# A change to a kernel

A Trainium2 kernel in Tile for eight cores. Each change is traced through the code before it is run; then its result is given, and at the end why.

## The inputs

From the reference program:

~~~python
D_MODEL = 1024
BATCH = 1
SEQ = 1024
DEPTH = 1
GRID_W = 64
CTX_LEN = 256
SSD_HEADS = 16
SSD_HEAD_DIM = 64
SSD_INNER = SSD_HEADS * SSD_HEAD_DIM
SSD_GROUPS = 2
SSD_STATE = 128
SSD_CONV = 5
SSD_CHUNK = 128
SSD_XBC = SSD_INNER + 2 * SSD_GROUPS * SSD_STATE
SSD_COLS = SSD_XBC + 2 * SSD_HEADS
FFT_GROUPS = 4
FFT_GROUP_DIM = 128
FFT_WIDTH = FFT_GROUPS * FFT_GROUP_DIM
GMLP_GROUPS = 4
GMLP_GROUP_DIM = 128
GMLP_WIDTH = GMLP_GROUPS * GMLP_GROUP_DIM
GMLP_CHUNK = 128
N_BRANCH = 3
D_FF = 2816
FFN_CONV = 3
EPS = 1e-6
OFF_DT = SSD_XBC
OFF_Z = SSD_COLS
OFF_FFT = OFF_Z + SSD_INNER
OFF_GMLP = OFF_FFT + FFT_WIDTH
OFF_GATE = OFF_GMLP + 2 * GMLP_WIDTH
IN_COLS = OFF_GATE + N_BRANCH * D_MODEL
IN_SPLIT = (OFF_DT, OFF_Z, OFF_FFT, OFF_GMLP, OFF_GATE)
kernel_name = "hybrid_ssd_fnet_gmlp_convffn_dit"
_first_inputs = setup_float32
_narrow_inputs = setup_float32
~~~

The reference program's inputs, by name, type and shape, before any split over the cores:

~~~text
x: bfloat16 [1, 1024, 1024]
c: bfloat16 [1, 1024]
ctx: bfloat16 [1, 256, 1024]
c_ctx: bfloat16 [1024]
w_mod: bfloat16 [1, 1024, 6144]
b_mod: bfloat16 [1, 6144]
norm1_w: bfloat16 [1, 1024]
w_in: bfloat16 [1, 1024, 7200]
ssd_conv_w: bfloat16 [1, 5, 1536]
ssd_conv_b: bfloat16 [1, 1536]
ssd_a_log: bfloat16 [1, 2, 16]
ssd_dt_bias: bfloat16 [1, 2, 16]
ssd_d: bfloat16 [1, 16]
ssd_norm_w: bfloat16 [1, 1024]
gmlp_w_s: bfloat16 [1, 4, 128, 128]
gmlp_b_s: bfloat16 [1, 4, 128]
w_ssd_o: bfloat16 [1, 1024, 1024]
w_fft_o: bfloat16 [1, 512, 1024]
w_gmlp_o: bfloat16 [1, 512, 1024]
w_out: bfloat16 [1, 1024, 1024]
norm2_w: bfloat16 [1, 1024]
ffn_w_up: bfloat16 [1, 1024, 5632]
ffn_conv_w: bfloat16 [1, 3, 5632]
ffn_conv_b: bfloat16 [1, 5632]
ffn_w_down: bfloat16 [1, 2816, 1024]
final_norm_w: bfloat16 [1024]
~~~

## The kernel

This version passes the check below. Parts that the changes do not touch are left out, as marked.

~~~python
import math
import numpy as np
import ml_dtypes
from concourse import mybir
import concourse.bass as bass
from concourse.libnrt import CoreAddress
from concourse.replica_groups import get_dma_mask_from_physical, logical_to_physical_core_id
AF = mybir.ActivationFunctionType
OP = mybir.AluOpType
BF = mybir.dt.bfloat16
F32 = mybir.dt.float32
EPS = 1e-6
RG = [list(range(8))]
def input_shard_spec():
    return {}
def _consts():
    i = np.arange(128)
    k, q = i[:, None], i[None, :]
    ident = (k == q)
    cst = np.concatenate([ident, k <= q, k >= q, np.ones((128, 128)), k > q, k < q], axis=1)
    ang = 2 * np.pi * np.outer(i, i) / 128.0
    s = 1.0 / math.sqrt(128.0)
# ... lines 23 to 33 left out
def kernel(tc, ins, outs):
    nc = tc.nc
    V, A, G, T, SY = nc.vector, nc.scalar, nc.gpsimd, nc.tensor, nc.sync
    DEP = mybir.DependencyInfo(mybir.DependencyClass.Sync, mybir.DependencyReason.DATA)
    def gate(load, after):
        if after is not None:
            tc.add_manual_dep(load.ins, after.ins.name, DEP, reason="pace")
        return load
# ... lines 42 to 46 left out
    pida = A.partition_id()
    def mm(out, lhsT, rhs, start, stop):
        return T.matmul(out, lhsT, rhs, start=start, stop=stop)
    with tc.sbuf_pool(name="P", bufs=1) as P, tc.psum_pool(name="PS", bufs=1) as PP:
        def ps(shape, dt=F32):
            return PP.tile(shape, dt, tag="ps", name="ps", bufs=5)
        def pj(shape, dt=F32):
            return PP.tile(shape, dt, tag="pj", name="pj", bufs=3)
        w_in = ins["w_in"][0].rearrange("(k p) c -> p k c", p=128)
        cst = P.tile([128, 6, 128], BF, name="cst")
        x_own = P.tile([128, 1024], BF, name="x_own")
        grecv = P.tile([128, 8, 384], BF, name="grecv")
        fgrecv = [P.tile([128, 8, 64], BF, name="fgrecv%d" % h) for h in range(2)]
        yrecv = P.tile([128, 8, 130], BF, name="yrecv")
        prmA = P.tile([128, 56], F32, name="prmA")
        prm = P.tile([128, 40], F32, name="prm")
        fcp = P.tile([128, 4, 44], F32, name="fcp")
        ab = P.tile([128, 2, 512], F32, name="ab")
        A2 = P.tile([128, 8], F32, name="A2")
        SH2 = P.tile([128, 8], F32, name="SH2")
        g12b = P.tile([128, 2, 1024], BF, name="g12b")
        fnwb = P.tile([128, 1024], BF, name="fnwb")
        ident = cst[:, 0, :]
        mh = P.tile([128, 2], F32, name="mh")
        V.memset(mh[:], -0.5)
        def rsq(ap):
            G.tensor_tensor(ap, ap, mh[:ap.shape[0], 0:ap.shape[1]], OP.pow)
        WA = P.tile([128, 8, 1024], BF, tag="WA", name="wssd")
        WB = P.tile([128, 8, 1024], BF, tag="WB", name="wfg")
        WC = P.tile([128, 8, 1024], BF, tag="WC", name="wout")
        hlT = P.tile([128, 8, 1280], BF, tag="K20b", name="hlT")
        xq = [P.tile([128, 4, 1024], BF, tag="K20a%d" % h, name="xq%d" % h) for h in range(2)]
        xq.append(P.tile([128, 2, 1024], BF, tag="K10", name="xq2"))
        wmod1 = P.tile([128, 8, 256], BF, tag="K4", name="wmod1")
        w_tok = P.tile([128, 8, 768], BF, tag="K12b", name="w_tok")
        S_ctx = tc.sbuf_pool(name="S", bufs=1)
        S = S_ctx.__enter__()
        pre = S.tile([128, 1], F32, name="pre")
# ... lines 85 to 88 left out
        cv = S.tile([128, 2, 8], BF, name="cv")
        A.dma_start(out=cv[:, 0, :], in_=ins["c"][0].rearrange("(p k) -> p k", p=128))
        A.dma_start(out=cv[:, 1, :], in_=ins["c_ctx"].rearrange("(p k) -> p k", p=128))
        cstr = cst_d[:, :].rearrange("p (a b) -> p a b", a=6)
        A.dma_start(out=cst[:, 0, :], in_=cstr[:, 0, :])
        prowA = S.tile([56, 128], BF, name="prowA")
        A.dma_start(out=prowA[0:8, :], in_=ins["norm1_w"][0].rearrange("(a b) -> a b", b=128))
        A.dma_start(out=prowA[8:56, :], in_=ins["b_mod"][0].rearrange("(a b) -> a b", b=128))
# ... lines 97 to 103 left out
        sc = S.tile([128, 8, 2], BF, name="silc")
        A.activation(sc[:].rearrange("p k v -> p v k"), cv[:], AF.Silu)
        sm1i = S.tile([128, 4], F32, name="sm1i")
        sm1 = S.tile([128, 16, 2], F32, name="sm1")
        pm = ps([128, 4])
        for t in range(2):
            for k in range(8):
                mm(pm[:, 2 * t:2 * t + 2], wmod1[:, k, t * 128:(t + 1) * 128], sc[:, k, :], k == 0, k == 7)
        first = V.tensor_copy(sm1i[:], pm[:])
        gate(SY.dma_start(out=xq[2][:], in_=ins["ctx"][0].rearrange("(c p) f -> p c f", p=128)), first)
        w_dt = S.tile([128, 8, 2, 2], BF, name="w_dt")
        for d in range(2):
            SY.dma_start(out=w_dt[:, :, d, :], in_=w_in[:, :, bass.ds(1536 + 16 * d + pid * 2, 2)])
        w_xbc = P.tile([128, 8, 3, 128], BF, tag="wx", name="w_xbc")
        for j in (2, 0, 1):
            SY.dma_start(out=w_xbc[:, :, j, :], in_=w_in[:, :, bass.ds(offs[j], 128)])
        prow = S.tile([40, 128], BF, name="prow")
# ... lines 121 to 128 left out
        hc = S.tile([128, 10], BF, name="hc")
# ... lines 130 to 132 left out
                     in_=ins["ssd_a_log"][0][:, bass.ds(pid * 2, 2)].partition_broadcast(128))
        SY.dma_start(out=hc[:, 8:10], in_=ins["ssd_d"][0][bass.ds(pid * 2, 2)].partition_broadcast(128))
        SY.dma_start(out=cst[:, 1:6, :], in_=cstr[:, 1:6, :])
        w_f = S.tile([128, 8, 128], BF, name="w_f")
        SY.dma_start(out=w_f[:], in_=w_in[:, :, bass.ds(2592 + g4 * 128, 128)])
        dftc = S.tile([128, 128], BF, name="dftc")
        SY.dma_start(out=dftc[:], in_=dft_d[bass.ds(pid, 1), :, :].rearrange("a p c -> (a p) c"))
# ... lines 140 to 142 left out
        SY.dma_start(out=w_tok[:, :, 384:768], in_=w_in[:, :, bass.ds(4128 + pid * 384, 384)])
        with tc.collective(replica_groups=RG, shared_outs=[sm1[:]], sems=1) as cc:
            inc = cc.remote_dma_broadcast_einops(sm1[:].rearrange("p (r t) v -> p r (t v)", r=8), sm1i[:],
                                                 remote_sem=cc.sems[0], repeat="R p f -> S p R f")
            cc.wait_inc(cc.sems[0], inc, acquire=[sm1[:]])
        ptp = pj([128, 56], BF)
        T.transpose(ptp[:], prowA[:], ident[:56, :56])
        V.tensor_copy(prmA[:], ptp[:])
        NW1, BM = 0, 8
        mod1 = S.tile([128, 16, 2], F32, name="mod1")
        A1 = S.tile([128, 8, 2], F32, name="A1")
        with tc.high_priority():
            V.tensor_tensor(mod1[:], sm1[:], prmA[:, BM:BM + 16].unsqueeze(2).to_broadcast([128, 16, 2]), OP.add)
            mod_ready = V.scalar_tensor_tensor(A1[:], mod1[:, 8:16, :], 1.0,
                                   prmA[:, NW1:NW1 + 8].unsqueeze(2).to_broadcast([128, 8, 2]), OP.add, OP.mult)
        ss = S.tile([128, 10], F32, name="ss")
        dgr = S.tile([128, 10, 128], BF, tag="dg", name="dgr")
        def stats(p2):
            for c in (2 * p2, 2 * p2 + 1):
                xc = xq[c // 4][:, c % 4, :]
                if c not in (1, 3, 5):
                    sq = S.tile([128, 1024], BF, tag="sq", name="sq")
                    A.activation(sq[:], xc, AF.Square, accum_out=ss[:, c:c + 1])
                else:
                    sq = S.tile([128, 1024], BF, tag="sqd", name="sqd")
                    V.tensor_tensor_reduce(sq[:], xc, xc, 1.0, 0.0, OP.mult, OP.add, ss[:, c:c + 1])
            sp = ss[:, 2 * p2:2 * p2 + 2]
            gate(V.tensor_scalar(sp, sp, 1.0 / 1024, EPS, OP.mult, OP.add), mod_ready if p2 == 4 else None)
# ... lines 171 to 203 left out
        NW2, SNW, CW, CB, BS = 0, 8, 16, 31, 34
        dg = S.tile([128, 2, 5, 128], BF, tag="dg", name="dg")
# ... lines 206 to 208 left out
        wmod2 = P.tile([128, 8, 512], BF, tag="K10", name="wmod2")
        SY.dma_start(out=x_own[:], in_=ins["x"][0][bass.ds(pid * 128, 128), :])
        gate(SY.dma_start(out=wmod2[:], in_=wm[:, :, bass.ds(2048 + pid * 512, 512)]), None)
        seqA = [P.tile([128, 2, 2, 2, 512], BF, tag="K20a%d" % h, name="seq%d" % h) for h in range(2)]
# ... lines 213 to 215 left out
        wsr = S.tile([128, 128], BF, name="wsr")
        gate(SY.dma_start(out=wsr[:], in_=ins["gmlp_w_s"][0][bass.ds(g4, 1), :, :].rearrange("a q s -> (a q) s")), None)
        frow = [S.tile([88, 128], BF, name="frow%d" % i) for i in range(2)]
# ... lines 219 to 229 left out
        cT = [S.tile([128, 1284], BF, name="cT%d" % j) for j in range(3)]
        def off(c):
            return c * 128 if c < 8 else 1028 + (c - 8) * 128
        for j in (2, 0, 1):
            raw = S.tile([128, 1288], BF, tag="raw", name="raw", bufs=2)
# ... lines 235 to 251 left out
            if j == 2:
                acc = S.tile([128, 1284], F32, tag="acc", name="acc")
# ... lines 254 to 264 left out
        xT, BT, CT = cT
        w_fT = S.tile([128, 8, 128], BF, tag="w_fT", name="w_fT")
# ... lines 267 to 275 left out
        hcf = S.tile([128, 10], F32, name="hcf")
        gate(V.tensor_copy(hcf[:], hc[:]), last_ev)
        eal = S.tile([128, 4], F32, name="eal")
        gate(A.activation(eal[:], hcf[:, 4:8], AF.Exp), last_ev)
        dtv = S.tile([128, 10, 4], F32, name="dtv")
        V.tensor_tensor(dtv[:], pdt[:], hcf[:, 0:4].unsqueeze(1).to_broadcast([128, 10, 4]), OP.add)
        dte = S.tile([128, 10, 4], F32, name="dte")
# ... lines 283 to 285 left out
        dt = S.tile([128, 10, 4], F32, name="dt")
        V.scalar_tensor_tensor(dt[:], dtv[:], 0.0, dte[:], OP.max, OP.add)
        la = S.tile([128, 10, 4], F32, name="la")
        V.scalar_tensor_tensor(la[:], dt[:], -1.0, eal[:].unsqueeze(1).to_broadcast([128, 10, 4]), OP.mult, OP.mult)
        lhl = S.tile([128, 2, 40], BF, name="lhl")
# ... lines 291 to 297 left out
        E = S.tile([128, 5, 10, 4], F32, name="E")
        A.activation(E[:].rearrange("p a c j -> p a (c j)"), pcum[:], AF.Exp)
        Ein = S.tile([128, 8, 4], F32, name="Ein")
        V.tensor_copy(Ein[:, :, 0:2], E[:, 0, 0:8, 0:2])
        V.tensor_copy(Ein[:, :, 2:4], E[:, 1, 0:8, 2:4])
        idD = S.tile([128, 2, 128], BF, name="idD")
        for h in range(2):
            V.tensor_scalar(idD[:, h, :], ident, hcf[:, 8 + h:9 + h], None, OP.mult)
        sm2i = S.tile([128, 8], F32, name="sm2i")
        sm2 = S.tile([128, 32, 2], F32, name="sm2")
# ... lines 308 to 316 left out
        x_tok = S.tile([128, 10, 128], BF, tag="raw", bufs=2, name="x_tok")
        B_tok = S.tile([128, 10, 128], BF, tag="raw", bufs=2, name="B_tok")
# ... lines 319 to 324 left out
        xdt = P.tile([128, 8, 4, 64], BF, tag="K10", name="xdt")
        xw = S.tile([128, 10, 4, 64], BF, name="xw")
        wE = S.tile([128, 10, 4], F32, name="wE")
# ... lines 328 to 330 left out
        for d in range(2):
            V.tensor_tensor(xw[:, :, 2 * d:2 * d + 2, :], xt4,
                            wE[:, :, 2 * d:2 * d + 2].unsqueeze(3).to_broadcast([128, 10, 2, 64]), OP.mult)
        for d in range(2):
            G.tensor_tensor(xdt[:, :, 2 * d:2 * d + 2, :], xt4[:, 0:8],
                            dt[:, 0:8, 2 * d:2 * d + 2].unsqueeze(3).to_broadcast([128, 8, 2, 64]), OP.mult)
        st = S.tile([128, 10, 4, 64], BF, tag="acc", name="st")
        for c2 in range(5):
            pst = ps([128, 2, 256])
            for q in range(2):
                c = 2 * c2 + q
                mm(pst[:, q, :], B_tok[:, c, :], xw[:, c, :, :].rearrange("p a e -> p (a e)"), True, True)
            A.copy(st[:, 2 * c2:2 * c2 + 2, :, :].rearrange("p c a e -> p c (a e)"), pst[:])
        prev = P.tile([128, 8, 4, 64], BF, tag="K4", name="prev")
        for d, eng, order in ((0, V, [8, 9] + list(range(8))), (1, G, [9, 8] + list(range(7, -1, -1)))):
            cur = None
            for n, c in enumerate(order):
                if c < 8:
                    A.copy(prev[:, c, 2 * d:2 * d + 2, :], cur[:])
                if n == 9:
                    break
                nxt = S.tile([128, 2, 64], F32, tag="S%d" % d, name="Sst", bufs=2)
                if n == 0:
                    eng.tensor_copy(nxt[:], st[:, c, 2 * d:2 * d + 2, :])
                elif d == 0:
                    for h in range(2):
                        eng.scalar_tensor_tensor(nxt[:, h, :], cur[:, h, :], E[:, 2, c, 2 * d + h:2 * d + h + 1],
                                                 st[:, c, 2 * d + h, :], OP.mult, OP.add)
                else:
                    eng.tensor_tensor(nxt[:], cur[:], E[:, 2, c, 2 * d:2 * d + 2].unsqueeze(2).to_broadcast([128, 2, 64]), OP.mult)
                    eng.tensor_tensor(nxt[:], nxt[:], st[:, c, 2 * d:2 * d + 2, :], OP.add)
                cur = nxt
        sz = S.tile([128, 8, 128], BF, name="sz")
        uv = S.tile([128, 8, 128], BF, tag="sqd", name="uv")
        Pt = S.tile([128, 8, 128], BF, tag="sq", name="Pt")
        tokmm = []
        for c in range(8):
            pa = pj([128, 384])
            for k in range(8):
                i = mm(pa[:], hlT[:, k, c * 128:(c + 1) * 128], w_tok[:, k, 0:384], k == 0, k == 7)
            tokmm.append(i)
            tz = S.tile([128, 2, 128], F32, tag="tz", name="tz", bufs=2)
            x2 = S.tile([128, 128], F32, tag="x2", name="x2", bufs=2)
            A.copy(Pt[:, c, :], pa[:, 256:384])
            A.activation(tz[:, 0, :], pa[:, 0:128], AF.Tanh, scale=0.5)
            A.activation(x2[:], pa[:, 128:256], AF.Square, scale=math.sqrt(0.044715))
            V.scalar_tensor_tensor(x2[:], x2[:], 1.0, pa[:, 128:256], OP.add, OP.mult)
            A.activation(tz[:, 1, :], x2[:], AF.Tanh, scale=math.sqrt(2 / math.pi))
            V.scalar_tensor_tensor(sz[:, c, :], tz[:, 0, :], 1.0, pa[:, 0:128], OP.add, OP.mult)
            V.scalar_tensor_tensor(uv[:, c, :], tz[:, 1, :], 1.0, pa[:, 128:256], OP.add, OP.mult)
        gsend = P.tile([128, 8, 384], BF, tag="wx", name="gsend")
        gmm = []
        def gate_unit(u):
            j, n = u % 3, u // 3
            pg = pj([128, 512])
            for k in range(8):
                mm(pg[:], w_tok[:, k, 384 + j * 128:384 + (j + 1) * 128], hlT[:, k, n * 512:(n + 1) * 512], k == 0, k == 7)
            A.activation(gsend[:, 4 * n:4 * n + 4, j * 128:(j + 1) * 128], pg[:].rearrange("p (c t) -> p c t", c=4),
                         AF.Tanh, scale=0.5)
        gate_unit(0)
        gate_unit(1)
        mod2 = S.tile([128, 32], F32, name="mod2")
        V.tensor_tensor(mod2[:], sm2[:, :, 0], prmA[:, BM + 16:BM + 48], OP.add)
        V.scalar_tensor_tensor(A2[:], mod2[:, 16:24], 1.0, prm[:, NW2:NW2 + 8], OP.add, OP.mult)
        V.tensor_copy(SH2[:], mod2[:, 8:16])
        for gi, t0 in ((0, 0), (1, 24)):
            for h in range(2):
                gb = S.tile([128, 4, 128], BF, tag="gb", name="gb", bufs=2)
                G.tensor_copy(gb[:], mod2[:, t0 + 4 * h:t0 + 4 * h + 4].unsqueeze(2).to_broadcast([128, 4, 128]))
                pg = pj([128, 4, 128])
                for k in range(4):
                    mm(pg[:, k, :], gb[:, k, :], ident, True, True)
                A.mul(g12b[:, gi, h * 512:(h + 1) * 512], pg[:].rearrange("p a b -> p (a b)"), (0.5, 1.0)[gi])
        for i in range(2):
            pfr = pj([128, 88], BF)
            T.transpose(pfr[:], frow[i][:], ident[:88, :88])
            V.tensor_copy(fcp[:, 2 * i:2 * i + 2, :], pfr[:].rearrange("p (a b) -> p a b", a=2))
        for k in range(8):
            V.tensor_tensor(WC[:, k, :], WC[:, k, :], g12b[:, 0, :], OP.mult)
        ysend = P.tile([128, 8, 130], BF, name="ysend")
        yssq = S.tile([128, 8], F32, name="yssq")
        for c in range(8):
            R = S.tile([128, 2, 2, 128], BF, tag="R", name="R", bufs=3)
            for d in range(2):
                for h in range(2):
                    V.tensor_scalar(R[:, d, h, :], cst[:, 1 + d, :], la[:, c, 2 * d + h:2 * d + h + 1], None, OP.mult)
            pd = ps([128, 2, 256])
            for d in range(2):
                mm(pd[:, d, :], cst[:, 4 + d, :], R[:, d, :, :].rearrange("p h q -> p (h q)"), True, True)
            L = S.tile([128, 2, 2, 128], BF, tag="L", name="L", bufs=3)
            A.activation(L[:].rearrange("p d h q -> p d (h q)"), pd[:], AF.Exp)
            pcb = ps([128, 128])
            o = off(c)
            mm(pcb[:], BT[:, o:o + 128], CT[:, o:o + 128], True, True)
            cbm = S.tile([128, 2, 128], BF, tag="cbm", name="cbm", bufs=2)
            V.tensor_tensor(cbm[:], pcb[:].unsqueeze(1).to_broadcast([128, 2, 128]), cst[:, 1:3, :], OP.mult)
            for h in range(2):
                V.tensor_tensor(L[:, :, h, :], L[:, :, h, :], cbm[:], OP.mult)
            py = ps([128, 384])
            for h in range(2):
                yh = py[:, 64 * h:64 * h + 64]
                mm(yh, idD[:, h, :], x_tok[:, c, 64 * h:64 * h + 64], True, False)
                for d in range(2):
                    mm(yh, L[:, d, h, :], xdt[:, c, 2 * d + h, :], False, d == 1)
            mm(py[:, 128:384], CT[:, o:o + 128], prev[:, c, :, :].rearrange("p a e -> p (a e)"), True, True)
            yo = S.tile([128, 4, 64], F32, tag="yo", name="yo", bufs=2)
            V.tensor_tensor(yo[:], py[:, 128:384].rearrange("p (a e) -> p a e", a=4),
                            Ein[:, c, :].unsqueeze(2).to_broadcast([128, 4, 64]), OP.mult)
            yy = S.tile([128, 128], F32, tag="yy", name="yy", bufs=2)
            V.tensor_tensor(yy[:], yo[:, 0:2, :].rearrange("p a e -> p (a e)"), yo[:, 2:4, :].rearrange("p a e -> p (a e)"), OP.add)
            V.tensor_tensor(yy[:], yy[:], py[:, 0:128], OP.add)
            V.tensor_tensor(ysend[:, c, 0:128], yy[:], sz[:, c, :], OP.mult)
            last_y = A.activation(yy[:], ysend[:, c, 0:128], AF.Square, accum_out=yssq[:, c:c + 1])
            if c == 4:
                mid_y = last_y
            if c in (0, 1, 3, 5):
                gate_unit(2 + (c + 1) // 2)
        V.tensor_copy(ysend[:, :, 128], yssq[:])
        V.tensor_tensor(ysend[:, :, 129], yssq[:], ysend[:, :, 128], OP.subtract)
        fgsend = [S.tile([128, 8, 64], BF, name="fgsend%d" % h) for h in range(2)]
        wsT = S.tile([128, 128], BF, name="wsT")
        pws = pj([128, 128], BF)
        T.transpose(pws[:], wsr[:], ident)
        A.mul(wsT[:], pws[:], 0.25)
        bs = S.tile([128, 1], F32, name="bs")
        V.tensor_scalar(bs[:], prm[:, BS:BS + 1], 0.5, None, OP.mult)
        psg = pj([128, 8, 64])
        mm(psg[:], wsT[:], uv[:, :, 64:128], True, True)
        V.scalar_tensor_tensor(fgsend[1][:], psg[:], bs[:], uv[:, :, 0:64], OP.add, OP.mult)
        Pf = S.tile([128, 2, 4, 128], BF, tag="w_fT", name="Pf")
        V.tensor_tensor(Pf[:, 0, :, :], Pt[:, 0:4, :], Pt[:, 4:8, :], OP.add)
        V.tensor_tensor(Pf[:, 1, :, :], Pt[:, 0:4, :], Pt[:, 4:8, :], OP.subtract)
        yfT = S.tile([64, 512, 2], BF, name="yfT")
        for par in range(2):
            pfy = pj([64, 512])
            n = 0
            for c in range(4):
                for b in range(2):
                    mm(pfy[:], Pf[:, par, c, 64 * b:64 * b + 64], seqA[c // 2][:, c % 2, par, b, :], n == 0, n == 7)
                    n += 1
            A.copy(yfT[:, :, par], pfy[:])
        ptf = pj([128, 8, 64], BF)
        yfv = yfT[:].rearrange("p a b -> p (a b)")
        for c in range(8):
            T.transpose(ptf[:, c, :], yfv[:, c * 128:(c + 1) * 128], ident[:64, :64])
        V.tensor_copy(fgsend[0][:], ptf[:])
        with tc.collective(replica_groups=RG, shared_outs=[grecv[:], yrecv[:], fgrecv[0][:], fgrecv[1][:]], sems=4) as cc:
            legs = [(gsend, grecv), (ysend, yrecv), (fgsend[1], fgrecv[1]), (fgsend[0], fgrecv[0])]
            incs = [cc.remote_dma_broadcast_einops(dst[:], src[:].rearrange("p s f -> p (s f)"),
                                                   remote_sem=sem, rearrange="R p (S f) -> S p R f")
                    for (src, dst), sem in zip(legs, cc.sems)]
            for (_, dst), sem, inc in zip(legs, cc.sems, incs):
                cc.wait_inc(sem, inc, acquire=[dst[:]])
        hot0 = pj([128, 512])
        for i in range(14):
            mm(hot0[:], L[:, 0, 0, :], CT[:, 0:512], True, True)
        yss = P.tile([128, 2], F32, name="yss")
        got_y = V.reduce_sum(yss[:], yrecv[:].rearrange("p (g r) f -> p g r f", g=2)[:, :, :, 128:130], axis=mybir.AxisListType.XY)
        wu = ins["ffn_w_up"][0].rearrange("(k p) (s i c) -> p k s i c", p=128, s=2, c=256)
        wup = [None] * 11
        def load_up(i, view, after):
            wup[i] = view
            for s in range(2):
                gate(SY.dma_start(out=view[:, :, s, :], in_=wu[:, :, s, i, :]), after)
        for n, (tag, cnt) in enumerate((("K20b", 2), ("K12b", 1), ("K20a0", 1), ("K20a1", 1), ("K10", 1))):
            t = P.tile([128, cnt, 8, 2, 256], BF, tag=tag, name="wupk%d" % n)
            for q in range(cnt):
                i = (0, 2, 3, 4, 5)[n] + q
                load_up(i, t[:, q], mid_y if n < 2 else got_y)
        S_ctx.__exit__(None, None, None)
        with tc.sbuf_pool(name="M", bufs=1, reuse_waits="tile") as M:
            for i in range(6, 11):
                t = M.tile([128, 8, 2, 256], BF, tag="wm", bufs=3, name="wupm%d" % i)
                load_up(i, t[:], got_y)
            pre2 = M.tile([128, 1], F32, name="pre2")
            A.activation(pre2[:], yss[:, 0:1], AF.Silu)
            gfl = grecv[:].rearrange("p r f -> p (r f)")
            tb = M.tile([128, 2, 512], F32, name="tb")
            t0 = M.tile([128, 2, 512], F32, name="t0")
            mT = M.tile([128, 8, 128], BF, name="mT")
            def branch(b, w, src, nk, dst):
                for h in range(2):
                    pb = ps([128, 4, 128])
                    for o in range(4):
                        for t in range(nk):
                            mm(pb[:, o, :], w[:, t, (4 * h + o) * 128:(4 * h + o + 1) * 128], src[:, t, :], t == 0, t == nk - 1)
                    g0 = b * 1024 + h * 512
                    V.scalar_tensor_tensor(dst[:, h, :], gfl[:, g0:g0 + 512], 1.0, pb[:].rearrange("p a b -> p (a b)"),
                                           OP.add, OP.mult)
            fT = P.tile([128, 8, 128], BF, name="fT")
            for b in (1, 0):
                ptm = ps([128, 4, 128], BF)
                for t in range(4):
                    T.transpose(ptm[:, t, :], fgrecv[b][:, 2 * t:2 * t + 2, :].rearrange("p a b -> p (a b)"), ident)
                A.copy(fT[:, 4 * b:4 * b + 4, :], ptm[:])
                branch(1 + b, WB[:, 4 * b:4 * b + 4], fT[:, 4 * b:4 * b + 4], 4, (ab, tb)[b])
            for h in range(2):
                G.tensor_tensor(ab[:, h, :], ab[:, h, :], tb[:, h, :], OP.add)
            yn = M.tile([128, 1024], BF, tag="yn", name="yn")
            V.tensor_scalar(yss[:], yss[:], 1.0 / 2048, EPS, OP.mult, OP.add)
            rsq(yss[:])
            for g in range(2):
                V.tensor_scalar(yn[:, g * 512:(g + 1) * 512].rearrange("p (r f) -> p r f", r=4),
                                yrecv[:, 4 * g:4 * g + 4, 0:128], yss[:, g:g + 1], 0.5, OP.mult, OP.mult)
            yT = M.tile([128, 8, 128], BF, name="yT")
            for g in range(2):
                pty = ps([128, 4, 128], BF)
                for t in range(4):
                    T.transpose(pty[:, t, :], yn[:, (4 * g + t) * 128:(4 * g + t + 1) * 128], ident)
                V.tensor_tensor(yT[:, 4 * g:4 * g + 4, :], pty[:],
                                prm[:, SNW + 4 * g:SNW + 4 * g + 4].unsqueeze(2).to_broadcast([128, 4, 128]), OP.mult)
            branch(0, WA, yT, 8, t0)
            for h in range(2):
                V.tensor_tensor(mT[:, 4 * h:4 * h + 4, :].rearrange("p a b -> p (a b)"), t0[:, h, :], ab[:, h, :], OP.add)
            xr = M.tile([128, 1024], F32, name="xr")
            x2sq = M.tile([128, 1024], BF, tag="yn", name="x2sq")
            s2 = M.tile([128, 2], F32, name="s2")
            for h in range(2):
                hs = slice(h * 512, (h + 1) * 512)
                po = ps([128, 512])
                for t in range(8):
                    mm(po[:], mT[:, t, :], WC[:, t, hs], t == 0, t == 7)
                V.tensor_tensor(xr[:, hs], po[:], x_own[:, hs], OP.add)
                A.activation(x2sq[:, hs], xr[:, hs], AF.Square, accum_out=s2[:, h:h + 1])
            r2 = M.tile([128, 1], F32, name="r2")
            hot = ps([128, 512])
            for i in range(14):
                mm(hot[:], mT[:, 0, :], WC[:, 0, 0:512], True, True)
            V.tensor_tensor(r2[:], s2[:, 0:1], s2[:, 1:2], OP.add)
            V.tensor_scalar(r2[:], r2[:], 1.0 / 1024, EPS, OP.mult, OP.add)
            rsq(r2[:])
            xn2 = M.tile([128, 1024], BF, name="xn2")
            for h in range(2):
                V.tensor_scalar(xn2[:, h * 512:(h + 1) * 512], xr[:, h * 512:(h + 1) * 512], r2[:], None, OP.mult)
            h2T = M.tile([128, 8, 128], BF, name="h2T")
            pths = [ps([128, 4, 128], BF) for _ in range(2)]
            for t in range(8):
                pth = pths[t % 2][:, t // 2:t // 2 + 1, :]
                T.transpose(pth[:, 0, :], xn2[:, t * 128:(t + 1) * 128], ident)
            for t in range(8):
                pth = pths[t % 2][:, t // 2:t // 2 + 1, :]
                if t % 2 == 0:
                    V.tensor_scalar(h2T[:, t, :], pth[:, 0, :], A2[:, t:t + 1], SH2[:, t:t + 1], OP.mult, OP.add)
                else:
                    A.activation(h2T[:, t, :], pth[:, 0, :], AF.Identity, bias=SH2[:, t:t + 1], scale=A2[:, t:t + 1])
            wd = ins["ffn_w_down"][0].rearrange("(i p) c -> p i c", p=128)
            wdn = []
            for n, (tag, i0, cnt) in enumerate((("WB", 0, 8), ("WA", 8, 8), ("WC", 16, 6))):
                t = P.tile([128, 8, 1024], BF, tag=tag, name="wdn%d" % n)
# ... lines 580 to 582 left out
            gT = M.tile([128, 22, 128], BF, name="gT")
            pdn = [ps([128, 512]) for _ in range(2)]
            def up(i2):
                pu = pj([128, 2, 2, 128])
                for s in range(2):
                    for q in range(2):
                        for k in range(8):
                            mm(pu[:, s, q, :], wup[i2][:, k, s, q * 128:(q + 1) * 128], h2T[:, k, :], k == 0, k == 7)
                ca = M.tile([128, 2, 2, 128], F32, tag="ca", name="ca", bufs=4)
                for s in range(2):
                    for q in range(2):
                        ti = s * 22 + 2 * i2 + q
                        A.activation(ca[:, s, q, :], pu[:, s, q, :], AF.Identity, bias=fcp[:, 3, ti:ti + 1],
                                     scale=fcp[:, 1, ti:ti + 1])
                        cr = ca[:, s, q, :].rearrange("p (r t) -> p r t", r=2)
                        pr = pu[:, s, q, :].rearrange("p (r t) -> p r t", r=2)
                        V.scalar_tensor_tensor(cr[:, :, 1:64], pr[:, :, 0:63], fcp[:, 0, ti:ti + 1], cr[:, :, 1:64],
                                               OP.mult, OP.add)
                        V.scalar_tensor_tensor(cr[:, :, 0:63], pr[:, :, 1:64], fcp[:, 2, ti:ti + 1], cr[:, :, 0:63],
                                               OP.mult, OP.add)
                sa = M.tile([128, 2, 128], F32, tag="sa", name="sa", bufs=2)
                A.activation(sa[:], ca[:, 0, :, :], AF.Silu)
                G.tensor_tensor(gT[:, 2 * i2:2 * i2 + 2, :], sa[:], ca[:, 1, :, :], OP.mult)
            def down(i2):
                for q in range(2):
                    i = 2 * i2 + q
                    for h in range(2):
                        mm(pdn[h][:], gT[:, i, :], wdn[i][:, h * 512:(h + 1) * 512], i == 0, i == 21)
            for i2 in range(11):
                up(i2)
                if i2 >= 6:
                    down(i2 - 6)
            for i2 in range(5, 11):
                down(i2)
            s3 = M.tile([128, 2], F32, name="s3")
            for h in range(2):
                hs = slice(h * 512, (h + 1) * 512)
                V.tensor_tensor(tb[:, h, :], pdn[h][:], g12b[:, 1, hs], OP.mult)
                V.tensor_tensor(xr[:, hs], xr[:, hs], tb[:, h, :], OP.add)
                A.activation(x2sq[:, hs], xr[:, hs], AF.Square, accum_out=s3[:, h:h + 1])
            V.tensor_tensor(r2[:], s3[:, 0:1], s3[:, 1:2], OP.add)
            V.tensor_scalar(r2[:], r2[:], 1.0 / 1024, EPS, OP.mult, OP.add)
            rsq(r2[:])
            fo = M.tile([128, 1024], BF, tag="yn", name="fo")
            fin = [P.tile([128, 8, 512], BF, tag="K20a%d" % h, name="fin%d" % h) for h in range(2)]
            for h in range(2):
                hs = slice(h * 512, (h + 1) * 512)
                V.scalar_tensor_tensor(fo[:, hs], xr[:, hs], r2[:], fnwb[:, hs], OP.mult, OP.mult)
            ov = outs[0][0].rearrange("(r p) f -> p r f", r=8)
            with tc.collective(replica_groups=RG, shared_outs=[f[:] for f in fin], sems=2) as cc:
                for arm in tc.SwitchCoreId([mybir.EngineType.Pool, mybir.EngineType.SP]):
                    r = arm.logical % 8
                    first_lg = arm.logical - r
                    root_phys = logical_to_physical_core_id(first_lg, arm.node_id_4)
                    root = CoreAddress.from_physical(root_phys)
                    mask = get_dma_mask_from_physical(arm.pa.phys, root_phys)
                    for h in range(2):
                        cc.remote_dma(fin[h][:, r, :], fo[:, h * 512:(h + 1) * 512], remote_sem=cc.sems[h],
# ... lines 641 to 649 left out
~~~

## The check

Each version is built for the chip and then run in the instruction-level simulator with its race detector on. The run must end, and the outputs must be finite and agree with the reference within bounds. A version can fail by a data race, a semaphore race, a deadlock, NaN or inf, wrong values, a read of memory that it has not written, or a refusal by the build. The simulator fills memory that was never written with NaN and refuses most reads of bytes that still belong to an earlier tile. Tile gives a tile its slot at its first write; tiles of one tag take their slots in the order in which the code first writes them, while other ready work may be reordered; a deadlock over slots is found when the kernel is built.

## Change 1, to the kernel above

~~~diff
--- before.py
+++ after.py
@@ -133,7 +133,7 @@
                      in_=ins["ssd_a_log"][0][:, bass.ds(pid * 2, 2)].partition_broadcast(128))
         SY.dma_start(out=hc[:, 8:10], in_=ins["ssd_d"][0][bass.ds(pid * 2, 2)].partition_broadcast(128))
         SY.dma_start(out=cst[:, 1:6, :], in_=cstr[:, 1:6, :])
-        w_f = S.tile([128, 8, 128], BF, name="w_f")
+        w_f = S.tile([128, 8, 128], BF, tag="sz", name="w_f")
         SY.dma_start(out=w_f[:], in_=w_in[:, :, bass.ds(2592 + g4 * 128, 128)])
         dftc = S.tile([128, 128], BF, name="dftc")
         SY.dma_start(out=dftc[:], in_=dft_d[bass.ds(pid, 1), :, :].rearrange("a p c -> (a p) c"))
@@ -360,24 +360,29 @@
                     eng.tensor_tensor(nxt[:], cur[:], E[:, 2, c, 2 * d:2 * d + 2].unsqueeze(2).to_broadcast([128, 2, 64]), OP.mult)
                     eng.tensor_tensor(nxt[:], nxt[:], st[:, c, 2 * d:2 * d + 2, :], OP.add)
                 cur = nxt
-        sz = S.tile([128, 8, 128], BF, name="sz")
+        sz = S.tile([128, 8, 128], BF, tag="sz", name="sz")
         uv = S.tile([128, 8, 128], BF, tag="sqd", name="uv")
-        Pt = S.tile([128, 8, 128], BF, tag="sq", name="Pt")
+        zuv = S.tile([128, 8, 384], BF, name="zuv")
+        Pt = zuv[:, :, 256:384]
         tokmm = []
         for c in range(8):
             pa = pj([128, 384])
             for k in range(8):
                 i = mm(pa[:], hlT[:, k, c * 128:(c + 1) * 128], w_tok[:, k, 0:384], k == 0, k == 7)
             tokmm.append(i)
-            tz = S.tile([128, 2, 128], F32, tag="tz", name="tz", bufs=2)
-            x2 = S.tile([128, 128], F32, tag="x2", name="x2", bufs=2)
-            A.copy(Pt[:, c, :], pa[:, 256:384])
-            A.activation(tz[:, 0, :], pa[:, 0:128], AF.Tanh, scale=0.5)
-            A.activation(x2[:], pa[:, 128:256], AF.Square, scale=math.sqrt(0.044715))
-            V.scalar_tensor_tensor(x2[:], x2[:], 1.0, pa[:, 128:256], OP.add, OP.mult)
-            A.activation(tz[:, 1, :], x2[:], AF.Tanh, scale=math.sqrt(2 / math.pi))
-            V.scalar_tensor_tensor(sz[:, c, :], tz[:, 0, :], 1.0, pa[:, 0:128], OP.add, OP.mult)
-            V.scalar_tensor_tensor(uv[:, c, :], tz[:, 1, :], 1.0, pa[:, 128:256], OP.add, OP.mult)
+            A.copy(zuv[:, c, :], pa[:])
+            if c % 2 == 0:
+                continue
+            cc2 = slice(c - 1, c + 1)
+            z_, u_ = zuv[:, cc2, 0:128], zuv[:, cc2, 128:256]
+            tz = S.tile([128, 2, 2, 128], F32, tag="tz", name="tz", bufs=2)
+            x2 = S.tile([128, 2, 128], F32, tag="x2", name="x2", bufs=2)
+            A.activation(tz[:, 0], z_, AF.Tanh, scale=0.5)
+            A.activation(x2[:], u_, AF.Square, scale=math.sqrt(0.044715))
+            V.scalar_tensor_tensor(x2[:], x2[:], 1.0, u_, OP.add, OP.mult)
+            A.activation(tz[:, 1], x2[:], AF.Tanh, scale=math.sqrt(2 / math.pi))
+            V.scalar_tensor_tensor(sz[:, cc2, :], tz[:, 0], 1.0, z_, OP.add, OP.mult)
+            V.scalar_tensor_tensor(uv[:, cc2, :], tz[:, 1], 1.0, u_, OP.add, OP.mult)
         gsend = P.tile([128, 8, 384], BF, tag="wx", name="gsend")
         gmm = []
         def gate_unit(u):
@@ -409,44 +414,45 @@
             V.tensor_tensor(WC[:, k, :], WC[:, k, :], g12b[:, 0, :], OP.mult)
         ysend = P.tile([128, 8, 130], BF, name="ysend")
         yssq = S.tile([128, 8], F32, name="yssq")
-        for c in range(8):
-            R = S.tile([128, 2, 2, 128], BF, tag="R", name="R", bufs=3)
-            for d in range(2):
+        with tc.high_priority():
+            for c in range(8):
+                R = S.tile([128, 2, 2, 128], BF, tag="R", name="R", bufs=3)
+                for d in range(2):
+                    for h in range(2):
+                        V.tensor_scalar(R[:, d, h, :], cst[:, 1 + d, :], la[:, c, 2 * d + h:2 * d + h + 1], None, OP.mult)
+                pd = ps([128, 2, 256])
+                for d in range(2):
+                    mm(pd[:, d, :], cst[:, 4 + d, :], R[:, d, :, :].rearrange("p h q -> p (h q)"), True, True)
+                L = S.tile([128, 2, 2, 128], BF, tag="L", name="L", bufs=3)
+                A.activation(L[:].rearrange("p d h q -> p d (h q)"), pd[:], AF.Exp)
+                pcb = ps([128, 128])
+                o = off(c)
+                mm(pcb[:], BT[:, o:o + 128], CT[:, o:o + 128], True, True)
+                cbm = S.tile([128, 2, 128], BF, tag="cbm", name="cbm", bufs=2)
+                V.tensor_tensor(cbm[:], pcb[:].unsqueeze(1).to_broadcast([128, 2, 128]), cst[:, 1:3, :], OP.mult)
                 for h in range(2):
-                    V.tensor_scalar(R[:, d, h, :], cst[:, 1 + d, :], la[:, c, 2 * d + h:2 * d + h + 1], None, OP.mult)
-            pd = ps([128, 2, 256])
-            for d in range(2):
-                mm(pd[:, d, :], cst[:, 4 + d, :], R[:, d, :, :].rearrange("p h q -> p (h q)"), True, True)
-            L = S.tile([128, 2, 2, 128], BF, tag="L", name="L", bufs=3)
-            A.activation(L[:].rearrange("p d h q -> p d (h q)"), pd[:], AF.Exp)
-            pcb = ps([128, 128])
-            o = off(c)
-            mm(pcb[:], BT[:, o:o + 128], CT[:, o:o + 128], True, True)
-            cbm = S.tile([128, 2, 128], BF, tag="cbm", name="cbm", bufs=2)
-            V.tensor_tensor(cbm[:], pcb[:].unsqueeze(1).to_broadcast([128, 2, 128]), cst[:, 1:3, :], OP.mult)
-            for h in range(2):
-                V.tensor_tensor(L[:, :, h, :], L[:, :, h, :], cbm[:], OP.mult)
-            py = ps([128, 384])
-            for h in range(2):
-                yh = py[:, 64 * h:64 * h + 64]
-                mm(yh, idD[:, h, :], x_tok[:, c, 64 * h:64 * h + 64], True, False)
-                for d in range(2):
-                    mm(yh, L[:, d, h, :], xdt[:, c, 2 * d + h, :], False, d == 1)
-            mm(py[:, 128:384], CT[:, o:o + 128], prev[:, c, :, :].rearrange("p a e -> p (a e)"), True, True)
-            yo = S.tile([128, 4, 64], F32, tag="yo", name="yo", bufs=2)
-            V.tensor_tensor(yo[:], py[:, 128:384].rearrange("p (a e) -> p a e", a=4),
-                            Ein[:, c, :].unsqueeze(2).to_broadcast([128, 4, 64]), OP.mult)
-            yy = S.tile([128, 128], F32, tag="yy", name="yy", bufs=2)
-            V.tensor_tensor(yy[:], yo[:, 0:2, :].rearrange("p a e -> p (a e)"), yo[:, 2:4, :].rearrange("p a e -> p (a e)"), OP.add)
-            V.tensor_tensor(yy[:], yy[:], py[:, 0:128], OP.add)
-            V.tensor_tensor(ysend[:, c, 0:128], yy[:], sz[:, c, :], OP.mult)
-            last_y = A.activation(yy[:], ysend[:, c, 0:128], AF.Square, accum_out=yssq[:, c:c + 1])
-            if c == 4:
-                mid_y = last_y
-            if c in (0, 1, 3, 5):
-                gate_unit(2 + (c + 1) // 2)
-        V.tensor_copy(ysend[:, :, 128], yssq[:])
-        V.tensor_tensor(ysend[:, :, 129], yssq[:], ysend[:, :, 128], OP.subtract)
+                    V.tensor_tensor(L[:, :, h, :], L[:, :, h, :], cbm[:], OP.mult)
+                py = ps([128, 384])
+                for h in range(2):
+                    yh = py[:, 64 * h:64 * h + 64]
+                    mm(yh, idD[:, h, :], x_tok[:, c, 64 * h:64 * h + 64], True, False)
+                    for d in range(2):
+                        mm(yh, L[:, d, h, :], xdt[:, c, 2 * d + h, :], False, d == 1)
+                mm(py[:, 128:384], CT[:, o:o + 128], prev[:, c, :, :].rearrange("p a e -> p (a e)"), True, True)
+                yo = S.tile([128, 4, 64], F32, tag="yo", name="yo", bufs=2)
+                V.tensor_tensor(yo[:], py[:, 128:384].rearrange("p (a e) -> p a e", a=4),
+                                Ein[:, c, :].unsqueeze(2).to_broadcast([128, 4, 64]), OP.mult)
+                yy = S.tile([128, 128], F32, tag="yy", name="yy", bufs=2)
+                V.tensor_tensor(yy[:], yo[:, 0:2, :].rearrange("p a e -> p (a e)"), yo[:, 2:4, :].rearrange("p a e -> p (a e)"), OP.add)
+                V.tensor_tensor(yy[:], yy[:], py[:, 0:128], OP.add)
+                V.tensor_tensor(ysend[:, c, 0:128], yy[:], sz[:, c, :], OP.mult)
+                last_y = A.activation(yy[:], ysend[:, c, 0:128], AF.Square, accum_out=yssq[:, c:c + 1])
+                if c == 4:
+                    mid_y = last_y
+                if c in (0, 1, 3, 5):
+                    gate_unit(2 + (c + 1) // 2)
+            V.tensor_copy(ysend[:, :, 128], yssq[:])
+            V.tensor_tensor(ysend[:, :, 129], yssq[:], ysend[:, :, 128], OP.subtract)
         fgsend = [S.tile([128, 8, 64], BF, name="fgsend%d" % h) for h in range(2)]
         wsT = S.tile([128, 128], BF, name="wsT")
         pws = pj([128, 128], BF)
@@ -460,7 +466,7 @@
         Pf = S.tile([128, 2, 4, 128], BF, tag="w_fT", name="Pf")
         V.tensor_tensor(Pf[:, 0, :, :], Pt[:, 0:4, :], Pt[:, 4:8, :], OP.add)
         V.tensor_tensor(Pf[:, 1, :, :], Pt[:, 0:4, :], Pt[:, 4:8, :], OP.subtract)
-        yfT = S.tile([64, 512, 2], BF, name="yfT")
+        yfT = S.tile([64, 512, 2], BF, tag="sq", name="yfT")
         for par in range(2):
             pfy = pj([64, 512])
             n = 0
@@ -499,7 +505,7 @@
                 load_up(i, t[:, q], mid_y if n < 2 else got_y)
         S_ctx.__exit__(None, None, None)
         with tc.sbuf_pool(name="M", bufs=1, reuse_waits="tile") as M:
-            for i in range(6, 11):
+            for i in range(6, 9):
                 t = M.tile([128, 8, 2, 256], BF, tag="wm", bufs=3, name="wupm%d" % i)
                 load_up(i, t[:], got_y)
             pre2 = M.tile([128, 1], F32, name="pre2")
@@ -519,6 +525,20 @@
                                            OP.add, OP.mult)
             fT = P.tile([128, 8, 128], BF, name="fT")
             for b in (1, 0):
+                if b == 0:
+                    yn = M.tile([128, 1024], BF, tag="yn", name="yn")
+                    V.tensor_scalar(yss[:], yss[:], 1.0 / 2048, EPS, OP.mult, OP.add)
+                    rsq(yss[:])
+                    for g in range(2):
+                        V.tensor_scalar(yn[:, g * 512:(g + 1) * 512].rearrange("p (r f) -> p r f", r=4),
+                                        yrecv[:, 4 * g:4 * g + 4, 0:128], yss[:, g:g + 1], 0.5, OP.mult, OP.mult)
+                    yT = M.tile([128, 8, 128], BF, name="yT")
+                    for g in range(2):
+                        pty = ps([128, 4, 128], BF)
+                        for t in range(4):
+                            T.transpose(pty[:, t, :], yn[:, (4 * g + t) * 128:(4 * g + t + 1) * 128], ident)
+                        V.tensor_tensor(yT[:, 4 * g:4 * g + 4, :], pty[:],
+                                        prm[:, SNW + 4 * g:SNW + 4 * g + 4].unsqueeze(2).to_broadcast([128, 4, 128]), OP.mult)
                 ptm = ps([128, 4, 128], BF)
                 for t in range(4):
                     T.transpose(ptm[:, t, :], fgrecv[b][:, 2 * t:2 * t + 2, :].rearrange("p a b -> p (a b)"), ident)
@@ -526,19 +546,6 @@
                 branch(1 + b, WB[:, 4 * b:4 * b + 4], fT[:, 4 * b:4 * b + 4], 4, (ab, tb)[b])
             for h in range(2):
                 G.tensor_tensor(ab[:, h, :], ab[:, h, :], tb[:, h, :], OP.add)
-            yn = M.tile([128, 1024], BF, tag="yn", name="yn")
-            V.tensor_scalar(yss[:], yss[:], 1.0 / 2048, EPS, OP.mult, OP.add)
-            rsq(yss[:])
-            for g in range(2):
-                V.tensor_scalar(yn[:, g * 512:(g + 1) * 512].rearrange("p (r f) -> p r f", r=4),
-                                yrecv[:, 4 * g:4 * g + 4, 0:128], yss[:, g:g + 1], 0.5, OP.mult, OP.mult)
-            yT = M.tile([128, 8, 128], BF, name="yT")
-            for g in range(2):
-                pty = ps([128, 4, 128], BF)
-                for t in range(4):
-                    T.transpose(pty[:, t, :], yn[:, (4 * g + t) * 128:(4 * g + t + 1) * 128], ident)
-                V.tensor_tensor(yT[:, 4 * g:4 * g + 4, :], pty[:],
-                                prm[:, SNW + 4 * g:SNW + 4 * g + 4].unsqueeze(2).to_broadcast([128, 4, 128]), OP.mult)
             branch(0, WA, yT, 8, t0)
             for h in range(2):
                 V.tensor_tensor(mT[:, 4 * h:4 * h + 4, :].rearrange("p a b -> p (a b)"), t0[:, h, :], ab[:, h, :], OP.add)
@@ -563,16 +570,17 @@
             for h in range(2):
                 V.tensor_scalar(xn2[:, h * 512:(h + 1) * 512], xr[:, h * 512:(h + 1) * 512], r2[:], None, OP.mult)
             h2T = M.tile([128, 8, 128], BF, name="h2T")
-            pths = [ps([128, 4, 128], BF) for _ in range(2)]
-            for t in range(8):
-                pth = pths[t % 2][:, t // 2:t // 2 + 1, :]
-                T.transpose(pth[:, 0, :], xn2[:, t * 128:(t + 1) * 128], ident)
-            for t in range(8):
-                pth = pths[t % 2][:, t // 2:t // 2 + 1, :]
-                if t % 2 == 0:
-                    V.tensor_scalar(h2T[:, t, :], pth[:, 0, :], A2[:, t:t + 1], SH2[:, t:t + 1], OP.mult, OP.add)
-                else:
-                    A.activation(h2T[:, t, :], pth[:, 0, :], AF.Identity, bias=SH2[:, t:t + 1], scale=A2[:, t:t + 1])
+            for t2 in range(4):
+                pth = ps([128, 2, 128], BF)
+                for q in range(2):
+                    t = 2 * t2 + q
+                    T.transpose(pth[:, q, :], xn2[:, t * 128:(t + 1) * 128], ident)
+                for q in range(2):
+                    t = 2 * t2 + q
+                    if t2 % 2 == 0:
+                        V.tensor_scalar(h2T[:, t, :], pth[:, q, :], A2[:, t:t + 1], SH2[:, t:t + 1], OP.mult, OP.add)
+                    else:
+                        A.activation(h2T[:, t, :], pth[:, q, :], AF.Identity, bias=SH2[:, t:t + 1], scale=A2[:, t:t + 1])
             wd = ins["ffn_w_down"][0].rearrange("(i p) c -> p i c", p=128)
             wdn = []
             for n, (tag, i0, cnt) in enumerate((("WB", 0, 8), ("WA", 8, 8), ("WC", 16, 6))):
@@ -583,7 +591,7 @@
             gT = M.tile([128, 22, 128], BF, name="gT")
             pdn = [ps([128, 512]) for _ in range(2)]
             def up(i2):
-                pu = pj([128, 2, 2, 128])
+                pu = (ps if i2 % 5 in (1, 3) else pj)([128, 2, 2, 128])
                 for s in range(2):
                     for q in range(2):
                         for k in range(8):
@@ -610,6 +618,10 @@
                         mm(pdn[h][:], gT[:, i, :], wdn[i][:, h * 512:(h + 1) * 512], i == 0, i == 21)
             for i2 in range(11):
                 up(i2)
+                if i2 == 1:
+                    t = P.tile([128, 2, 8, 2, 256], BF, tag="K20b", name="wupl")
+                    for q in range(2):
+                        load_up(9 + q, t[:, q], None)
                 if i2 >= 6:
                     down(i2 - 6)
             for i2 in range(5, 11):
~~~

### Trace

1. Hunks in order.
   - `w_f` moves to S tag `sz`, the tag of `sz`.
   - `zuv` [128,8,384] bf16 is new, and `Pt` becomes a view of it.
   - `tz` and `x2` double, and the token loop works on pairs of chunks.
   - The SSD loop goes under `tc.high_priority()`.
   - `yfT` moves to tag `sq`.
   - `wm` keeps 3 slots but holds tiles 6 to 8. Tiles 9 and 10 go to `wupl`, tag `K20b`.
   - The `yn`/`yT` block moves inside the `b == 0` trip.
   - `pths` becomes four `pth` tiles.
   - `pu` alternates between `ps` and `pj`.

2. Tag `sz`: does `sz` overwrite a live `w_f`? Both take 8*128*2 = 2048 bytes. `w_f` is written first by its DMA and `sz` much later, in the token loop. The lines that read `w_f` are left out (267 to 275 declare its successor's neighbourhood), but any accesses through the tile name are tracked. Its consumer `w_fT` gives way in turn to `Pf`. No printed line reads `w_f` after `sz` starts.

3. Token loop. For c=0, `A.copy(zuv[:, 0, :], pa[:])` writes 384 columns and then `continue`. For c=1, chunk 1 is copied and `cc2 = slice(0, 2)`. For c=5 it is 4:6, and for c=7 it is 6:8. `z_` and `u_` are [128,2,128], and `tz[:, 0]`, `x2[:]` and `sz[:, cc2, :]` have the same shape. Every chunk is written before its pair is read. `Pt` is columns 256 to 383 of `zuv`, written by the same copies before `Pf` reads them. Rounding the preactivations to bf16 costs about 2^-9 relative, and `sz`/`uv` were already bf16, so this does not suggest wrong values. All operands here are SBUF or a plain PSUM read by ScalarE, which the Trainium skill allows.

4. Tag `sq`: `Pt` leaves it and `yfT` enters, at 512*2*2 = 2048 bytes against 1024*2 = 2048 for the `sq` tiles. The squares in `stats` are finished accumulators long before `yfT`. `yfT` occupies partitions 0 to 63 only and is read as `ident[:64, :64]` transposes. No clash.

5. High priority. Can the loop starve its own inputs? It uses `ps` tiles and, at c = 0, 1, 3, 5, `gate_unit(2)`, `(3)`, `(4)`, `(5)` with `pj`. First writes of a tag follow the code's order, so those `pj` tiles come behind the `pa`, `pg` and `pfr` tiles. None of these depends on the SSD loop. Dependencies run forward and no cycle appears. `mid_y` is still set at c=4.

6. FFN weights. `wup` 0,1 are in K20b, 2 in K12b, 3 and 4 in K20a0/1, 5 in K10, and 6 to 8 in `wm`. `wupl` is created after `up(1)` has been traced, so its load waits for the last reads of `wupk0`; entries 9 and 10 are filled before `up(9)`. Its size is 2*8*2*256*2 = 16384 bytes, within K20b's 20480. Nothing needed by `up(0)` or `up(1)` is loaded behind it on that path.

7. PSUM. `i2 % 5 in (1, 3)` picks i2 = 1, 3, 6, 8 for `ps`. First writes run pu1, pu3, pu6, pdn0, pdn1, pu8. `pdn` holds two of five slots until the end, leaving three for `pu8`. `pj` serves 0, 2, 4, 5, 7, 9, 10. Each `pu` is 2*2*128*4 = 2048 bytes, one bank. The four `pth` tiles are 512 bytes each, padded to a bank. For t2=0, t is 0,1 on VectorE; for t2=3, t is 6,7 on ScalarE, so all eight columns of `h2T` are written. The moved `yT` is still written before `branch(0, WA, yT, ...)`.

8. SBUF space: growth is `zuv` 6144, `tz` +2048, `x2` +1024, minus 2048 for `w_f`/`sz` and 2048 for `yfT`: +5120 bytes. Pool P in bytes:
   - `cst` 1536, `x_own` 2048, `grecv` 6144, `fgrecv` 2048, `yrecv` 2080: 13856.
   - `prmA` 224, `prm` 160, `fcp` 704, `ab` 4096, `A2` and `SH2` 64, `g12b` 4096, `fnwb` 2048, `mh` 8: 11400.
   - WA, WB, WC 49152; K20b 20480; K20a0/1 16384; K10 8192; K4 4096; K12b 12288; wx 6144: 116736.
   - `ysend` 2080, `yss` 8, `fT` 2048: 4136.

   P is 146128.

9. Pool S after the change, printed tiles only:
   - Small early tiles (`pre`, `cv`, `prowA`, `silc`, `sm1i`, `sm1`, `w_dt`, `prow`, `hc`) 808; `sz` 2048; `dftc` 256; `mod1`, `A1`, `ss` 232: 3344.
   - `dg` 2560, `sq` and `sqd` 4096, `wsr` 256, `frow` 512, `cT` 7704, `raw` 5152, `acc` 5136, `w_fT` 2048: 27464, running 30808.
   - `hcf` to `lhl` 856, `E` 800, `Ein` 128, `idD` 512, `sm2i` and `sm2` 288, `xw` 5120, `wE` 160, the state tiles 2048: 9912, running 40720.
   - `zuv` 6144, `tz` 4096, `x2` 2048, `mod2` 128, `gb` 2048: 14464, running 55184.
   - `R` 3072, `L` 3072, `cbm` 1024, `yssq` 32, `yo` 2048, `yy` 1024, `fgsend` 2048, `wsT` 256, `bs` 4: 12580, running 67764.

   P plus S is 213892 bytes. The Trainium skill puts usable SBUF on trn2 at about 208 KiB per partition after the 16 KiB descriptor scratch: 212992. The total is 900 over, before padding and any tile in the left-out lines.

10. Does the passing version agree with this limit? It is 213892 - 5120 = 208772, which leaves 4220 bytes for padding and unseen tiles, so it fits. Both pools are open together: `S_ctx.__exit__` comes only after the `wupk` loads, and P encloses everything. M opens after S has gone and its printed sum, near 63000, stays under the 66864 that P leaves.

11. Weighing. The data flow, slot orders and PSUM banks of the changed parts close. The space sum does not: S grows by 5120 bytes where at most 4220 were free. A refusal at build comes before any run. The remaining doubt is the exact size of the usable area, which the Trainium skill gives only as approximate; were it slightly larger, the riskiest access would be `wupl` in K20b, closed by its wait on `up(1)`'s reads of `wupk0`. The forecast is that the build refuses for lack of space.

Verdict before the run: the build refuses it (chance of passing: 35 in 100).

### Result

The version was refused by the build.

~~~text
ValueError: Not enough space for pool "S" with 66.4375 kb per partition, max_allocated=0 in MemoryType.SB. There was 65.09375 kb per partition left
Pool allocated at kernel.py:104
~~~

## Trying a fix

Steps 8 to 11 found it. Pool "S" needs 66.4375 KiB, 68032 bytes; P leaves 65.09375, 66656. At least 1376 bytes must go. `yo` can follow the finished `x2` tiles: both take 1024 bytes in two slots, so sharing frees 2048 and keeps the paired token loop.

~~~diff
--- before.py
+++ after.py
@@ -440,5 +440,5 @@
                         mm(yh, L[:, d, h, :], xdt[:, c, 2 * d + h, :], False, d == 1)
                 mm(py[:, 128:384], CT[:, o:o + 128], prev[:, c, :, :].rearrange("p a e -> p (a e)"), True, True)
-                yo = S.tile([128, 4, 64], F32, tag="yo", name="yo", bufs=2)
+                yo = S.tile([128, 4, 64], F32, tag="x2", name="yo", bufs=2)
                 V.tensor_tensor(yo[:], py[:, 128:384].rearrange("p (a e) -> p a e", a=4),
                                 Ein[:, c, :].unsqueeze(2).to_broadcast([128, 4, 64]), OP.mult)
~~~

S falls to 65984 bytes, 672 below what was left. The new risk is a slot cycle: `yo` waits for the last reads of `x2`, but the token loop precedes it, uses `pj` and needs nothing from the SSD loop, whose `ysend` needs `sz` anyway. M sums to about 63100 bytes and fits. What remains is a second fault hidden behind the refusal, in `wupl`, the alternating `pu` or the high priority; their slot orders close. Chance of passing: 86 in 100.

The patched version passed the check.

The run confirms that the shortage was the only fault that the check found; the patched version was not run on a chip. The patch cures the fault for the check and keeps every part of the change. It gives up the separate `yo` slots, so the first two `yo` tiles wait for the last reads of `x2`. The `gb` slots have the same size and number, so joining them would free the same 2048 bytes; that variant was not run.

## Why change 1 failed

The rule that decides the case is the builder's: a pool must fit in the bytes per partition that the pools still open around it leave, and here P stays open beside S. Before the change S was 5120 bytes smaller and had 3744 to spare. Two of the retaggings each give back a slot, but moving `Pt` out of `sq` frees nothing, because the squares still hold that slot.

On a chip. The build refuses this version, so no program exists and nothing reaches a chip.

The trace in hindsight. The forecast was right. Steps 8 to 10 decided it: growth of 5120 bytes against at most 4220 free holds, and the message narrows the free part to 3744. The printed-tile sum for S, 67764, recounts exactly; the builder's figure is 268 bytes more, likely left-out tiles or padding. One figure is superseded: "the 66864 that P leaves" in step 10 is 208 too high, and M, near 63000, still fits. Step 2 rested on left-out readers of `w_f`. The message gives the bytes left for S, not the whole usable size, but that is enough to settle the doubt in step 11. No second fault was named, and the patched version passes with the tag sharing, the priority and `wupl` in place.

To carry over. To judge a change that adds, enlarges or retags tiles in a pool that is nearly full, add the net bytes per partition slot by slot to the pool's size before the change, counting a retagged tile as a saving only if its old slot disappears or shrinks, and compare the sum with what the enclosing open pools leave.
